# A change to a kernel

A Trainium2 kernel in raw Bass. Each change is traced through the code before it is run; then its result is given, and at the end why.

## The inputs

From the reference program:

~~~python
D_MODEL = 1024
BATCH = 1
SEQ = 256
DEPTH = 1
D_RNN = 1024
RNN_BLOCKS = 8
RNN_BLOCK_W = D_RNN // RNN_BLOCKS
CONV_W = 4
LRU_C = 8.0
N_HEADS = 8
HEAD_DIM = 128
D_ATTN = N_HEADS * HEAD_DIM
ROT_DIM = HEAD_DIM // 4
ROPE_THETA = 500000.0
DILATED_GROUPS = ((128, 1), (512, 4), (2048, 16))
NEG_INF = -1e30
IN_WIDTHS = (D_RNN, D_RNN, D_ATTN, D_ATTN, D_ATTN, D_ATTN, D_MODEL, D_MODEL)
D_IN = sum(IN_WIDTHS)
IN_SPLITS = [int(s) for s in np.cumsum(IN_WIDTHS)[:-1]]
NORM_EPS = 1e-6
DEPTH_2 = 2
PLE_DIM = 256
D_FF = 2816
EPS = 1e-6
ROPE_THETA_2 = 10000.0
RET_THETA = 10000.0
N_NORMS = 7
A_HEADS = 4
A_DK = 128
A_DV = 128
A_CHUNK = 64
B_Q_HEADS = 8
B_KV_HEADS = 2
B_HEAD_DIM = 64
B_WINDOW = 128
B_BLOCK = 128
C_HEADS = 4
C_DK = 256
C_DV = 512
C_CHUNK = 128
N_EVEN = (DEPTH_2 + 1) // 2
N_ODD = DEPTH_2 // 2
A_KW = A_HEADS * A_DK
A_VW = A_HEADS * A_DV
B_QW = B_Q_HEADS * B_HEAD_DIM
B_KW = B_KV_HEADS * B_HEAD_DIM
EVEN_IN = 2 * A_KW + 2 * A_VW + B_QW + 2 * B_KW
def setup_inputs(seed=0):
    out = dict(first_inputs(seed))
    for name, value in second_inputs(seed + 1).items():
        if name != "x":
            out[name + "_2"] = value
    return out
def setup_inputs(seed=0):
    import zlib
    import numpy as np
    out = dict(_drawn_inputs(seed))
    spreads = {}
    factors = {'g_norm': 8.0,
     'b_mod': 4.484,
     'b_gate': 27.388,
     'conv_b': 7.419,
     'b_a': 63.762,
     'b_x': 50.495,
     'hgrn_lb_2': 6.031}
    for name, (base, spread) in spreads.items():
        noise = np.random.default_rng([zlib.crc32(name.encode()), seed]).standard_normal(out[name].shape)
        drawn = base * np.exp(spread * noise) if base else spread * noise
        out[name] = __import__('jax').numpy.asarray(drawn.astype(out[name].dtype))
    for name, factor in factors.items():
        out[name] = (out[name] * factor).astype(out[name].dtype)
    return out
~~~

## The kernel

This version passes the check below. Parts that the changes do not touch are left out, as marked.

~~~python
import math
from contextlib import ExitStack
import numpy as np
import concourse.bass as bass
from concourse import mybir
from concourse.alu_op_type import AluOpType as ALU
F32 = mybir.dt.float32
F32R = mybir.dt.float32r
I32 = mybir.dt.int32
ACT = mybir.ActivationFunctionType
AX_X = mybir.AxisListType.X
P = 128
SEQ, D = 256, 1024
TOK = SEQ // P
KC = D // P
UNIT = 2048
RING = 4
BANK = 512
EPS = 1e-6
NEG = -1e30
HEADS, HD = 8, 128
ROT1 = HD // 4
CONV_W = 4
# ... lines 24 to 31 left out
B_HEADS, B_HD, B_KV = 8, 64, 2
C_HEADS, C_DK, C_DV = 4, 256, 512
FREQ1, FREQB, FREQC = ROT1 // 2, B_HD // 2, C_DK // 2
FREQS = FREQ1 + FREQB + FREQC
# ... lines 36 to 38 left out
N_MOD1, N_MOD2 = 8, 4
U_IN, U_OUT = 32, 12
U_GATE = 20
# ... lines 42 to 50 left out
SLOTS = 8 * 11
HEAD_SLOT = 38
CONV = ((11, 12, 13), (51, 52, 53))
GATE_R, GATE_I, DECAY, GATED = (17, 57), (20, 59), (20, 60), (21, 61)
# ... lines 55 to 63 stand in the diff
SWA_MIXES = (15, 17, 20, 22)
ODD_Q, ODD_K, ODD_G0, ODD_G1, ODD_V0, ODD_V1, ODD_O0, ODD_O1 = range(8)
# ... lines 66 to 69 left out
COL, _at = {}, 0
for _name, _n in (("c", 8), ("g_norm", 8), ("b_mod", 16), ("conv_w", 32), ("conv_b", 8), ("b_a", 8),
                  ("b_x", 8), ("lam", 8), ("lb", 8)):
    COL[_name] = _at
    _at += _n
N_COLS = _at
SETUP = N_COLS + 8 + FREQS + P
def build(nc, io):
    with ExitStack() as ctx:
        def sem(name):
            return ctx.enter_context(nc.semaphore(name))
        base = [(nc.sbuf_usable_end - nc.sbuf_bytes_remaining + 31) // 32 * 32]
        def placed(name, shape, dtype, at):
            return nc.alloc_sbuf_tensor_at(name, shape, dtype, offset=at)
        def sb(name, shape, dtype=F32):
            at = base[0]
# ... lines 86 to 88 left out
        raw = sb("raw", [P, RING, UNIT])
        whi = sb("whi", [P, RING, UNIT], F32R)
        wlo = sb("wlo", [P, RING, UNIT], F32R)
        mod_raw = placed("mod_raw", [P, N_MOD1, UNIT], F32, base[0] - 8 * RING * UNIT)
        h = sb("h", [P, TOK, D])
        xn = sb("xn", [P, TOK, D])
        feeds = sb("feeds", [P, 2, KC, SEQ], F32R)
        feed_hi, feed_lo = feeds[:, 0, :, :], feeds[:, 1, :, :]
# ... lines 97 to 99 left out
        bgate = placed("bgate", [P, 2 * D], F32, g_at)
        sin_t = sb("sin_t", [P, TOK, FREQS])
        cos_t = sb("cos_t", [P, TOK, FREQS])
        c_act = sb("c_act", [P, KC])
        mod = sb("mod", [P, 16])
        scale_g = sb("scale_g", [P, KC])
# ... lines 106 to 117 left out
        rs = sb("rs", [P, 4])
# ... lines 119 to 131 left out
        cols, ident = setup[:, 0:N_COLS], setup[:, N_COLS + 8:SETUP - FREQS]
# ... lines 133 to 146 left out
        base[0] = pool_at
# ... lines 148 to 152 left out
        ang = placed("ang", [P, TOK, FREQS], F32, qk_at)
        trn = placed("trn", [P, TOK, FREQS], F32, qk_at + 4 * TOK * FREQS)
        red = placed("red", [P, TOK, FREQS], F32, qk_at + 8 * TOK * FREQS)
        mod_more = placed("mod_more", [P, 2, UNIT], F32, base[0] - 4 * TOK * D)
# ... lines 157 to 167 stand in the diff
        ig = sb("ig", [P, 4, SEQ])
        rope1_a = placed("rope1_a", [P, HEADS, 2, FREQ1], F32, yat_at)
        rope1_b = placed("rope1_b", [P, HEADS, 2, FREQ1], F32, yat_at + 8 * HEADS * FREQ1)
# ... lines 171 to 176 stand in the diff
        gate_part = placed("gate_part", [P, D], F32, w_ax_at)
        pt1 = sb("pt1", [P, 3 * P])
        bias1 = sb("bias1", [P, 3 * P])
        not0 = sb("not0", [P, SEQ])
        is0 = sb("is0", [P, SEQ])
        ones = sb("ones", [P, P])
        base[0] = pool_at
# ... lines 184 to 193 left out
        base[0] = pool_at
        base[0] = pool_at + 4 * TOK * D
# ... lines 196 to 225 left out
        base[0] = pool_at
# ... lines 227 to 235 left out
        acc = [ctx.enter_context(nc.psum_tensor(f"acc{t}", [P, 2 * BANK], F32)) for t in range(TOK)]
        turn = ctx.enter_context(nc.psum_tensor("turn", [P, 2, BANK], F32))
        aux = ctx.enter_context(nc.psum_tensor("aux", [P, 2, BANK], F32))
        setup_loaded = sem("setup_loaded")
        x_loaded = [sem(f"x_loaded{t}") for t in range(TOK)]
        block1_loaded = sem("block1_loaded")
        loaded = [sem(f"loaded{i}") for i in range(RING)]
# ... lines 243 to 246 left out
        hi_ready = sem("hi_ready")
        lo_ready = sem("lo_ready")
        unit_used = sem("unit_used")
# ... lines 250 to 261 stand in the diff
        turned = [sem(f"turned{i}") for i in range(2)]
        moved = [sem(f"moved{i}") for i in range(2)]
        fed_hi = sem("fed_hi")
# ... lines 265 to 270 left out
        act_step, dve_step, pool_step = sem("act_step"), sem("dve_step"), sem("pool_step")
        c_ready, first_fed = sem("c_ready"), sem("first_fed")
# ... lines 273 to 302 left out
        def lanes(t):
# ... lines 304 to 321 stand in the diff
            return [ap[:, P * i:P * i + P] for i in range(n)]
# ... lines 323 to 325 left out
        def _(act):
            n = {"u": 0, "e": [0, 0], "first": 0, "used": 0, "tb": 0, "ss": 0, "h": 0, "ple": 0, "mix": 0, "pre": 0,
                 "scaled": 0, "made": 0}
            def hi(times=1, it=None):
                for _ in range(times):
                    u = n["u"]
                    n["u"] += 1
                    if u >= U_TOTAL:
# ... lines 334 to 343 stand in the diff
                n["e"][t] += 1
                if t == 0:
                    n["first"] += 1
                    act.wait_ge(first_sums, n["first"] if it is None else it + n["first"])
                else:
                    n["used"] += units
                    act.wait_ge(unit_used, n["used"] if it is None else it * RING + n["used"])
# ... lines 351 to 362 left out
            def next_turn(it=None):
                b, k = n["tb"] % 2, n["tb"] // 2
                n["tb"] += 1
                act.wait_ge(turned[b], (0 if it is None else it) + (k + 1))
                return b
            def feed(dst, t, parts=2):
                for i in range(parts):
                    b = next_turn()
                    act.activation(dst[:, 4 * i:4 * i + 4, lanes(t)],
                                   turn[:, b, :].rearrange("p (c s) -> p c s", c=4), ACT.Copy).then_inc(fed_hi, 1)
# ... lines 373 to 375 left out
            def load_gains(dst, src, signal):
                act.dma_start(dst[:, :], src.partition_broadcast(P)).then_inc(signal, 16)
# ... lines 378 to 409 stand in the diff
                    act.activation(xn[:, t, :], acc[t][:, :], ACT.Copy).then_inc(acc_free[t], 1)
                elif g == G_V:
                    sums(t)
                    act.activation(v1[:, t, :], acc[t][:, :], ACT.Copy).then_inc(acc_free[t], 1)
                elif g in (G_XZ0, G_XZ1):
                    sums(t)
                    act.activation(xn[:, t, 0:BANK], acc[t][:, 0:BANK], ACT.Copy).then_inc(staged_act, 1)
# ... lines 417 to 420 left out
                elif g in (G_GR, G_GA):
                    sums(t)
                    act.wait_ge(acc_free[t], n["e"][t])
                    dst = sgr if g == G_GR else sga
# ... lines 425 to 461 left out
            def gates(half, which):
# ... lines 463 to 473 left out
                if which == 1:
# ... lines 475 to 478 left out
                    for c in range(4):
                        act.activation(xr[:, c, CONV_W - 1:], rg[:, c, :], ACT.Tanh,
                                       scale=sp8[:, 4 * half + c:4 * half + c + 1]).then_inc(tanh_done, 1)
            def decays(half):
                act.wait_ge(tanh_done, 4 * half + 4)
                for c in range(4):
                    act.activation(rg[:, c, :], rg[:, c, :], ACT.Exp,
                                   scale=nsp8[:, 4 * half + c:4 * half + c + 1]).then_inc(
# ... lines 487 to 498 left out
            for s in range(SLOTS + 1):
                g, j = s // 8, s % 8
                if s == SLOTS:
                    hi()
                if s == HEAD_SLOT + 2 * (HEADS - 1):
# ... lines 504 to 516 stand in the diff
                    feed(feed_hi, 0)
                if j in (5, 6, 7) or (j == 0 and 0 < s < SLOTS and g != G_GA + 1):
                    hi()
# ... lines 520 to 839 left out
            def odd():
# ... lines 841 to 866 left out
                for s in range(8 * ODD_O1 + 2):
# ... lines 868 to 883 left out
                    if s in ODD_TURNS:
                        n["tb"] += 1
                        b = next_turn()
                        act.activation((qcT if s < 15 else kcT)[:, 4:8, lanes(ODD_TURNS[s])],
                                       turn[:, b, :].rearrange("p (c s) -> p c s", c=4), ACT.Copy)\
                            .then_inc(moved[b], 1)
# ... lines 890 to 897 left out
            embedding(1)
# ... lines 899 to 926 stand in the diff
                sp.dma_start(raw[:, j, :], io["units"][N_MOD1 + U_GATE + j]).then_inc(loaded[j], 16)
            for j in range(RING):
                wait_gate_used(sp, j)
                sp.dma_start(raw[:, j, :], io["units"][raw_of(U_GATE) + j]).then_inc(loaded[j], 16)
            with sp.Fori(0, U_TOTAL // RING - U_GATE // RING - 1) as it:
                for j in range(RING):
                    wait_rest(sp, U_GATE + j, it)
                    sp.dma_start(raw[:, j, :], io["units"][bass.ds(it * RING + (raw_of(U_GATE) + RING + j), 1)][0])\
                        .then_inc(loaded[j], 16)
            for u in range(U_TOTAL // RING * RING, U_TOTAL):
                wait_rest(sp, u - RING)
                sp.dma_start(raw[:, u % RING, :], io["units"][raw_of(u)]).then_inc(loaded[u % RING], 16)
            stages = 1 + 2 * 4
            for t in range(TOK):
                for half in range(2):
                    part = slice(BANK * half, BANK * half + BANK)
# ... lines 943 to 946 left out
        def _(pool):
# ... lines 948 to 980 left out
            def rstd_heads(i, heads, width):
                n["ssm"] += 1
                pool.wait_ge(sqm_ready, n["ssm"])
                step(pool.tensor_scalar(msm[:, i, 0:heads], ssm[:, i, 0:heads], 1.0 / width, EPS,
                                        ALU.mult, ALU.add))
                pool.tensor_tensor(rsm[:, i, 0:heads], msm[:, i, 0:heads], mhalf[:, 0:heads], ALU.pow)\
                    .then_inc(rstdm_ready, 1)
            step(pool.memset(mhalf[:, :], -0.5))
# ... lines 989 to 994 stand in the diff
            for layer in range(2):
                norms()
                if layer == 0:
                    pool.wait_ge(even_loaded, 16 * 5)
                    for t in range(TOK):
                        pool.wait_ge(silu_ready, t + 1)
                        pool.tensor_tensor(sga2[:, t, :, :], sga2[:, t, :, :],
                                           onorm_a[:, :].rearrange("p (o d) -> p o d", o=1)
                                           .to_broadcast([P, A_HEADS, P]), ALU.mult).then_inc(gated, 1)
                    for t in range(TOK):
                        rstd_heads(t, A_HEADS, P)
                else:
                    pool.wait_ge(odd_loaded, 16 * 2)
                    for pair in range(2):
                        for t in range(TOK):
                            pool.wait_ge(acc_free[t], gates_at[TOK * pair + t])
                            part = sgc[:, t, 2 * pair:2 * pair + 2, :]
# ... lines 1012 to 1023 left out
        def _(dve):
# ... lines 1025 to 1027 left out
            def mark(ins):
                n["step"] += 1
                ins.then_inc(dve_step, 1)
            def settle():
                dve.wait_ge(dve_step, n["step"])
            def lo(times=1, it=None):
                for _ in range(times):
                    u = n["u"]
                    n["u"] += 1
                    if u >= U_TOTAL:
                        return
                    dve.wait_ge(hi_ready, u + 1 if it is None else it * RING + (u + 1))
                    dve.tensor_tensor(wlo[:, u % RING, :], raw[:, u % RING, :],
                                      whi[:, u % RING, :].bitcast(F32), ALU.subtract).then_inc(lo_ready, 1)
# ... lines 1042 to 1052 left out
            def next_turn(it=None):
                b, k = n["tb"] % 2, n["tb"] // 2
                n["tb"] += 1
                dve.wait_ge(turned[b], k + 1 if it is None else it + (k + 1))
                return b
# ... lines 1058 to 1071 left out
            def next_rstd():
                i = n["rs"] % 4
                n["rs"] += 1
                dve.wait_ge(rstd_ready, n["rs"])
                return rs[:, i:i + 1]
# ... lines 1077 to 1090 left out
            def add_out(t, out, next_norm):
                r = next_rstd()
                for half in range(2):
                    ins = dve.scalar_tensor_tensor(h[:, t, halves[half]], out[:, halves[half]], r, h[:, t, halves[half]],
# ... lines 1095 to 1106 left out
            def rotate(t, heads, half, table, a, b, width):
# ... lines 1108 to 1116 left out
                dve.tensor_tensor(x, a[:, :, :, :], b[:, :, :, :], ALU.add).then_inc(staged_dve, 1)
            dve.wait_ge(setup_loaded, 16)
            lam = cols[:, COL["lam"]:COL["lam"] + KC]
            mark(dve.tensor_scalar(tiny[:, 0, :], lam, -1.0, None, ALU.mult))
            settle()
# ... lines 1122 to 1194 stand in the diff
                for t in range(TOK):
                    mark(dve.tensor_scalar(ang[:, t, ROPE1], invf[:, ROPE1], pos_f[:, t:t + 1], None, ALU.mult))
                    mark(dve.tensor_scalar(ang[:, t, FREQ1:], invf[:, FREQ1:], pos_f[:, TOK + t:TOK + t + 1], None,
                                           ALU.mult))
                settle()
            def reduced(table, shift):
                two_pi, parts = 2 * math.pi, []
                rest = two_pi
                for _ in range(3):
                    scale = 2.0 ** (7 - math.floor(math.log2(rest)))
                    parts.append(math.floor(rest * scale) / scale)
                    rest -= parts[-1]
                parts.append(rest)
                big = 1.5 * 2.0 ** 23
                mark(dve.tensor_scalar(trn[:, :, :], ang[:, :, :], 1.0 / two_pi, shift, ALU.mult, ALU.add))
                settle()
                mark(dve.tensor_scalar(trn[:, :, :], trn[:, :, :], big, big, ALU.add, ALU.subtract))
                settle()
                src = ang
                for part in parts:
                    mark(dve.scalar_tensor_tensor(red[:, :, :], trn[:, :, :], -part, src[:, :, :], ALU.mult, ALU.add))
                    settle()
                    src = red
                if shift:
                    mark(dve.tensor_scalar(red[:, :, :], red[:, :, :], math.pi / 2, None, ALU.add))
# ... lines 1220 to 1225 stand in the diff
                mark(dve.tensor_scalar(z, e, 2.0, None, ALU.add))
# ... lines 1227 to 1250 left out
                dve.wait_ge(block1_loaded, 16 * 4)
                mark(dve.tensor_copy(not0[:, :], pos_row[:, :]))
                settle()
# ... lines 1254 to 1261 stand in the diff
                n["pre"] += 1
# ... lines 1263 to 1271 left out
            def block1_sums(g, t):
# ... lines 1273 to 1278 left out
                elif g in (G_GR, G_GA):
                    sums(t)
                    dve.wait_ge(scores_ready, HEADS)
                    dst, at = (sgr, 0) if g == G_GR else (sga, D)
# ... lines 1283 to 1326 left out
            def conv(half, tap):
                dve.wait_ge(conv_begun, 4 * half + 4)
                for c in range(4):
                    f = COL["conv_w"] + 8 * tap + 4 * half + c
                    ins = dve.scalar_tensor_tensor(xc[:, c, :], xr[:, c, tap:tap + SEQ], cols[:, f:f + 1],
# ... lines 1332 to 1631 left out
            def even():
# ... lines 1633 to 1777 left out
                for t in range(TOK):
                    dve.wait_ge(rstdm_ready, t + 1)
                    for a in range(A_HEADS):
                        ins = dve.scalar_tensor_tensor(ymix[:, t, P * a:P * a + P], aux[:, t, P * a:P * a + P],
# ... lines 1782 to 1801 left out
            def odd():
# ... lines 1803 to 1812 left out
                def gate_out(k):
# ... lines 1814 to 1816 left out
                    for e in range(2):
                        y = sgc[:, t, 2 * pair + e, :]
                        ins = dve.scalar_tensor_tensor(y, aux[:, e, :], rsm[:, k, e:e + 1], y, ALU.mult, ALU.mult)
# ... lines 1820 to 1860 left out
        def _(pe):
# ... lines 1862 to 1870 left out
            def rounded(out, xh, xl, wh, first):
                pe.matmul(out, xh, wh, start=first, stop=False)
                pe.matmul(out, xl, wh, start=False, stop=False)
            def wide(u, i, t, it=None):
                s, out = u % RING, acc[t][:, BANK * (i // 2):BANK * (i // 2) + BANK]
                for k in range(4):
                    c, w = 4 * (i % 2) + k, slice(BANK * k, BANK * k + BANK)
                    rounded(out, feed_hi[:, c, lanes(t)], feed_lo[:, c, lanes(t)], whi[:, s, w], c == 0)
                rest(u, t, it)
                for k in range(4):
                    c, w = 4 * (i % 2) + k, slice(BANK * k, BANK * k + BANK)
                    last = pe.matmul(out, feed_hi[:, c, lanes(t)], wlo[:, s, w], start=False, stop=c == KC - 1)
                return last
# ... lines 1884 to 1906 left out
            def unit(u, t, it=None):
                if t == 0:
                    pe.wait_ge(hi_ready, u + 1 if it is None else it * RING + (u + 1))
# ... lines 1910 to 1912 left out
            def ends(ins, t, last):
                if t == 1:
                    ins.then_inc(unit_used, 1)
                elif last:
                    ins.then_inc(first_sums, 1)
            def turns(parts, it=None):
                b, k = n["tb"] % 2, n["tb"] // 2
                n["tb"] += 1
                if k:
                    pe.wait_ge(moved[b], k if it is None else it + k)
                for i, part in enumerate(parts):
                    last = pe.transpose(turn[:, b, P * i:P * i + P], part, ident[:, :])
                last.then_inc(turned[b], 1)
# ... lines 1926 to 1954 left out
            def group_deep(count, xh, xl, chunk, first, last, hooks):
                u0 = n["u"]
                n["u"] += count
                for t in range(TOK):
                    if first:
                        ready(t)
                    for i in range(count):
                        if hooked(count, i, t) and hooks[t] is not None:
                            hooks[t]()
                        unit(u0 + i, t)
                        ins = deep(u0 + i, i, t, xh, xl, chunk + 2 * i, first and i == 0, last and i == count - 1)
# ... lines 1966 to 2024 stand in the diff
                    feed_rows(xn[:, t, :], staged_dve, "dve")
                    if g == G_K and t == 1:
                        keys_turned.append(n["tb"] // 2)
                elif g in (G_XZ0, G_XZ1):
                    n["act"] += 1
                    pe.wait_ge(staged_act, n["act"])
                    turns(chunks(xn[:, t, 0:BANK]))
                    pe.wait_ge(acc_free[t], g + 1)
                    turns(chunks(xn[:, t, BANK:D]))
                elif g == G_GA:
                    pe.wait_ge(mixed_read, HEADS)
                    feed_rows(yat[:, t, :])
                elif g == G_OR:
                    feed_rows(xn[:, t, :], staged_dve, "dve")
                elif g == G_WO:
                    feed_normed(xn[:, t, :])
# ... lines 2041 to 2070 left out
            def head_mix(i):
# ... lines 2072 to 2077 left out
                v = slice(HD * i, HD * i + HD)
                pe.matmul(aux[:, 0, 3 * P:], pt1[:, 0:P], v1[:, 0, v], start=True, stop=True)
# ... lines 2080 to 2096 stand in the diff
                    gates((GATE_R, GATE_I)[which].index(s), which)
                if k == 1 and 1 <= a <= HEADS:
                    head_mix(a - 1)
                if s == GATEB_SLOT:
                    pe.wait_ge(mixed_read, HEADS)
                    wait_gate_used(pe, N_MOD2 - 1)
                    for b in range(2):
# ... lines 2104 to 2116 stand in the diff
                        pe.wait_ge(rnn_fed, t + 1)
                    elif g > G_GA:
# ... lines 2119 to 2124 left out
            def ffn(second, layer):
# ... lines 2126 to 2131 left out
                def turned_rounded(u, half, c):
                    s = u % RING
                    for b in range(2):
                        both = acc[c][:, BANK * b:BANK * b + BANK]
                        for k in range(4):
                            kc, at = 4 * half + k, BANK * k + SEQ * b + P * c
                            pe.matmul(both, whi[:, s, at:at + P], feeds[:, :, kc, :], start=kc == 0, stop=False)
                def turned_rest(u, half, c):
                    s = u % RING
                    for b in range(2):
                        for k in range(4):
                            kc, at = 4 * half + k, BANK * k + SEQ * b + P * c
# ... lines 2144 to 2457 left out
def constants():
# ... lines 2459 to 2467 left out
    bias1 = np.where(count > 0, np.log(np.maximum(count, 1)), NEG)
# ... lines 2469 to 2479 left out
    return {"ident": np.eye(P, dtype=f32), "bias1": tiles(bias1), "bias_b": tiles(bias_b),
            "mask_a": np.ascontiguousarray(mask_a, f32), "reset_a": reset,
            "decay": np.ascontiguousarray(decay, f32), "invf": invf.astype(f32)}
def kernel(**inputs):
# ... lines 2484 to 2488 left out
    w_in = a["w_in"][0].reshape(D, 8, D)
    x_r, z_r, q, k, v, z_a, g_r, g_a = (w_in[:, i] for i in range(8))
    half = [slice(0, BANK), slice(BANK, D)]
    first = [x_r[:, half[0]], z_r[:, half[0]], q, k, v, z_a]
# ... lines 2493 to 2499 stand in the diff
    units += [deep_units(w) for w in (a["w_out_attn"][0], a["w_out_rnn"][0], a["w_o"][0])]
    kw = A_HEADS * P
    swa_q = even_in[:, 4 * kw:5 * kw].reshape(D, B_KV, B_HEADS // B_KV, B_HD).transpose(0, 2, 1, 3).reshape(D, kw)
    even_kv = even_in[:, 5 * kw:].reshape(KC, P, 256).transpose(1, 0, 2).reshape(1, P, UNIT)
# ... lines 2504 to 2518 left out
    units = np.concatenate(units)
# ... lines 2520 to 2543 left out
    io = {name: nc.dram_tensor(f"in_{name}", y.shape, mybir.dt.from_np(y.dtype), kind="ExternalInput").ap()
          for name, y in arrays.items()}
# ... lines 2546 to 2549 left out
~~~

## The check

Each version is built for the chip and then run in the instruction-level simulator with its race detector on. The run must end, and the outputs must be finite and agree with the reference within bounds. A version can fail by a data race, a semaphore race, a deadlock, NaN or inf, wrong values, a read of memory that it has not written, or a refusal by the build. The simulator fills memory that was never written with NaN and refuses most reads of bytes that still belong to an earlier tile.

## Change 1, to the kernel above

~~~diff
--- before.py
+++ after.py
@@ -55,9 +55,10 @@
 RECURRENCE, KEPT, MULT, SCAN = (25, 61), (25, 65), (27, 67), (28, 67)
 TABLES_SLOT, PARAMETERS_SLOT, COLUMNS_SLOT = 10, 12, 18
 MOD2_SLOT, MOD2_UNITS, GATEB_SLOT = 30, (33, 34, 35, 36), 74
-FIRST_ORDER = ((0, 0), (0, 1), (1, 0), (1, 1), (2, 0), (3, 0), (2, 1), (3, 1))
-MOD_PE = ((0, 2), (0,))
-MOD_DVE = ((1, 3, 4, 5, 6, 7), (1, 2, 3, 4, 5, 6, 7))
+FIRST_PARTS = KC // 2
+MOD_PE = (0, 1, 6)
+REST_POOL = (1, 3)
+FIRST_TURNS_SLOT = 8
 EVEN_TURNS = ("q0 k0 q1 k1 f0 g0 p0 p4 p1 p5 f1 g1 p2 p6 p3 p7 s0 s1 h0 h1").split()
 SWA_SCORES = (11, 13, 15, 17)
 SWA_TURNS = (14, 16, 19, 21)
@@ -157,11 +158,12 @@
         v1 = sb("v1", [P, TOK, D])
         yat_at = base[0]
         yat = sb("yat", [P, TOK, D])
-        mod_part = placed("mod_part", [P, 2 * D], F32, yat_at)
+        c_row = placed("c_row", [P, D], F32, yat_at)
         sz_at = base[0]
         sz = sb("sz", [P, KC, SEQ])
         full = placed("full", [P, KC, SEQ], F32, sz_at)
         xr = sb("xr", [P, 4, CONV_W - 1 + SEQ])
+        xc_at = base[0]
         xc = sb("xc", [P, 4, SEQ])
         rg = sb("rg", [P, 4, SEQ])
         ig_at = base[0]
@@ -171,6 +173,8 @@
         gate_b = placed("gate_b", [P, D], F32, ig_at)
         w_ax_at = base[0]
         w_ax = sb("w_ax", [P, 2, 2, 4, P])
+        mod_late = [placed("mod_late0", [P, UNIT], F32, xc_at), placed("mod_late1", [P, UNIT], F32, w_ax_at)]
+        mod_junk = [placed("mod_junk0", [P, D], F32, yat_at + 4 * D), placed("mod_junk1", [P, D], F32, ig_at)]
         s1_at = base[0]
         s1 = sb("s1", [P, 2, 3 * P])
         pos_row = placed("pos_row", [P, SEQ], I32, s1_at)
@@ -250,12 +254,10 @@
         mod_used = sem("mod_used")
         mod_loaded = [sem(f"mod_loaded{r}") for r in range(N_MOD1)]
         mod_columns = sem("mod_columns")
-        shift_part, scale_part = sem("shift_part"), sem("scale_part")
-        columns_read = sem("columns_read")
-        mod_summed = sem("mod_summed")
+        row_spread, row_copied = sem("row_spread"), sem("row_copied")
         mod_done = sem("mod_done")
         x_staged = [sem(f"x_staged{t}") for t in range(TOK)]
-        first_full = sem("first_full")
+        x_turned, chunk_made = sem("x_turned"), sem("chunk_made")
         first_sums = sem("first_sums")
         mix_ready = sem("mix_ready")
         acc_free = [sem(f"acc_free{t}") for t in range(TOK)]
@@ -304,18 +306,17 @@
             return slice(P * t, P * t + P)
         def wait_rest(engine, u, it=None):
             engine.wait_ge(lo_ready, u + 1 if it is None else it * RING + (u + 1))
-        def mod_source(half, r):
-            pair, part = r // 2, slice(D * (r % 2), D * (r % 2) + D)
-            if half == 0:
-                return mod_raw[:, pair, part]
-            return mod_raw[:, RING + 2 + pair, part] if pair < 2 else mod_more[:, pair - 2, part]
-        def by_kind(ap, half):
-            return ap.rearrange("p (s f) -> p s f", s=2)[:, :, 4 * half:4 * half + 4]
-        def mod_count(half, r):
-            return half * len(MOD_DVE[0]) + MOD_DVE[half].index(r) + 1
-        MODS_USED = len(MOD_DVE[0]) + len(MOD_DVE[1])
+        def mod_home(j):
+            homes = [mod_raw[:, k, :] for k in (2, 3, RING + 2, RING + 3)]
+            homes += [mod_more[:, 0, :], mod_more[:, 1, :], mod_late[0][:, :], mod_late[1][:, :]]
+            return homes[j]
+        def mod_column_out(j):
+            return acc[j][:, BANK:BANK + 1] if j < 2 else turn[:, 0, j:j + 1]
+        def first_rows_out(c):
+            bank = turn if c < KC // 2 else aux
+            return bank[:, c // 2 % 2, SEQ * (c % 2):SEQ * (c % 2) + SEQ]
         def wait_gate_used(engine, r):
-            engine.wait_ge(mod_used, MODS_USED + r + 1)
+            engine.wait_ge(mod_used, r + 1)
         def by_two(ap):
             return ap.rearrange("p (i n) -> p i n", i=2)
         def chunks(ap, n=4):
@@ -334,10 +335,9 @@
                         return
                     more = 0 if it is None else it
                     act.wait_ge(loaded[u % RING], more * 16 + 16 * (loads_of(u) // RING + 1))
-                    if u < RING:
-                        act.wait_ge(mod_columns, min(u + 1, 2))
-                        act.wait_ge(mod_used, mod_count(0, 2 * u + 1))
-                    else:
+                    if 2 <= u < RING:
+                        act.wait_ge(mod_done, u - 1)
+                    if u >= RING:
                         act.wait_ge(unit_used, more * RING + (u - RING + 1))
                     act.activation(whi[:, u % RING, :], raw[:, u % RING, :], ACT.Copy).then_inc(hi_ready, 1)
             def sums(t, units=RING, it=None):
@@ -378,32 +378,33 @@
             def first_rows():
                 act.wait_ge(rstd_ready, 1)
                 act.activation(xn[:, 0, :], h[:, 0, :], ACT.Copy, scale=rs[:, 0:1]).then_inc(x_staged[0], 1)
-            def first_feed(half, t):
-                b = next_turn()
-                act.wait_ge(mod_done, half + 1)
-                for c in range(4):
-                    f = 4 * half + c
-                    act.activation(full[:, f, lanes(t)], turn[:, b, P * c:P * c + P], ACT.Identity,
-                                   bias=mod[:, f:f + 1], scale=scale_g[:, f:f + 1])\
-                        .then_inc(moved[b] if c == 3 else first_full, 1)
-                act.wait_ge(first_full, 3 * (2 * half + t + 1))
-                act.wait_ge(moved[b], half + 1)
-                part = (slice(None), slice(4 * half, 4 * half + 4), lanes(t))
-                act.activation(feed_hi[part], full[part], ACT.Copy).then_inc(fed_hi, 1)
+            def first_feed(c):
+                act.wait_ge(mod_done, c + 1)
+                act.wait_ge(x_turned, c // 2 + 1)
+                for dst in (full, feed_hi):
+                    ins = act.activation(dst[:, c, :], first_rows_out(c), ACT.Identity,
+                                         bias=mod[:, c:c + 1], scale=scale_g[:, c:c + 1])
+                ins.then_inc(chunk_made, 1)
             act.wait_ge(setup_loaded, 16)
             act.activation(c_act[:, :], cols[:, COL["c"]:COL["c"] + KC], ACT.Silu).then_inc(c_ready, 1)
             act.wait_ge(x_loaded[0], 16)
             square_sum(h[:, 0, :], xn[:, 0, :])
-            first_rows()
             act.wait_ge(x_loaded[1], 16)
             square_sum(h[:, 1, :], xn[:, 1, :])
+            act.wait_ge(row_spread, 1)
+            act.activation(c_row[:, :], acc[1][:, :], ACT.Copy).then_inc(row_copied, 1)
+            first_rows()
             hi()
-            first_feed(0, 0)
-            first_feed(0, 1)
-            hi(2)
-            first_feed(1, 0)
+            first_feed(0)
+            first_feed(1)
             hi()
-            first_feed(1, 1)
+            first_feed(2)
+            first_feed(3)
+            hi()
+            first_feed(4)
+            hi()
+            for c in (5, 6, 7):
+                first_feed(c)
             def block1_sums(g, t):
                 if g in (G_Q, G_K):
                     sums(t)
@@ -504,13 +505,15 @@
                     head_exp(HEADS - 1)
                 if s == 8 * (G_GA + 1):
                     hi()
-                if j == 0 and s:
+                if j == 0 and s > 8:
                     block1_sums(g - 1, 1)
                 if s == SLOTS:
                     after_h()
                     pre_square(0, v1[:, 0, :])
                 if j == (4 if g else 6):
                     block1_sums(g, 0)
+                if s == 7:
+                    block1_sums(0, 1)
                 if j == 7 and g < G_WO:
                     block1_turned(g, 0)
                 if s == SLOTS - 1:
@@ -899,28 +902,27 @@
         @block.sync
         def _(sp):
             sp.dma_start(setup[:, :], io["setup"]).then_inc(setup_loaded, 16)
-            for pair in (0, 1):
-                sp.dma_start(mod_raw[:, pair, :], io["units"][pair]).then_inc(mod_loaded[pair], 16)
-            sp.dma_start(h[:, 0, :], io["x"][lanes(0), :]).then_inc(x_loaded[0], 16)
-            for pair in (2, 3):
-                sp.dma_start(mod_raw[:, pair, :], io["units"][pair]).then_inc(mod_loaded[pair], 16)
-            sp.dma_start(h[:, 1, :], io["x"][lanes(1), :]).then_inc(x_loaded[1], 16)
-            sp.dma_start(raw[:, 0, :], io["units"][N_MOD1]).then_inc(loaded[0], 16)
-            sp.dma_start(mod_raw[:, RING + 2, :], io["units"][4]).then_inc(mod_loaded[4], 16)
-            sp.dma_start(raw[:, 1, :], io["units"][N_MOD1 + 1]).then_inc(loaded[1], 16)
-            sp.dma_start(mod_raw[:, RING + 3, :], io["units"][5]).then_inc(mod_loaded[5], 16)
-            for pair in (2, 3):
-                sp.dma_start(mod_more[:, pair - 2, :], io["units"][4 + pair]).then_inc(mod_loaded[4 + pair], 16)
-            for j in (2, 3):
-                sp.dma_start(raw[:, j, :], io["units"][N_MOD1 + j]).then_inc(loaded[j], 16)
-            sp.dma_start(w_ax[:, :, :, :, :], io["w_ax"]).then_inc(block1_loaded, 16)
-            sp.dma_start(bias1[:, :], io["bias1"]).then_inc(block1_loaded, 16)
-            sp.dma_start(bgate[:, :], io["b_gate"].partition_broadcast(P)).then_inc(block1_loaded, 16)
-            sp.dma_start(pos_row[:, :], io["pos_row"].partition_broadcast(P)).then_inc(block1_loaded, 16)
-            with sp.Fori(0, U_GATE // RING - 1) as it:
+            for t in range(TOK):
+                sp.dma_start(h[:, t, :], io["x"][lanes(t), :]).then_inc(x_loaded[t], 16)
+            for kind, i in (("mod", 0), ("unit", 0), ("mod", 1), ("unit", 1), ("mod", 2), ("mod", 3), ("mod", 4),
+                            ("unit", 2), ("mod", 5), ("unit", 3), ("mod", 6), ("mod", 7)):
+                if kind == "mod":
+                    sp.dma_start(mod_home(i), io["units"][i]).then_inc(mod_loaded[i], 16)
+                else:
+                    sp.dma_start(raw[:, i, :], io["units"][N_MOD1 + i]).then_inc(loaded[i], 16)
+            for j in range(RING):
+                wait_rest(sp, j)
+                sp.dma_start(raw[:, j, :], io["units"][N_MOD1 + RING + j]).then_inc(loaded[j], 16)
+                if j == 1:
+                    sp.wait_ge(mod_done, KC)
+                    sp.dma_start(w_ax[:, :, :, :, :], io["w_ax"]).then_inc(block1_loaded, 16)
+                    sp.dma_start(bias1[:, :], io["bias1"]).then_inc(block1_loaded, 16)
+                    sp.dma_start(bgate[:, :], io["b_gate"].partition_broadcast(P)).then_inc(block1_loaded, 16)
+                    sp.dma_start(pos_row[:, :], io["pos_row"].partition_broadcast(P)).then_inc(block1_loaded, 16)
+            with sp.Fori(0, U_GATE // RING - 2) as it:
                 for j in range(RING):
-                    wait_rest(sp, j, it)
-                    sp.dma_start(raw[:, j, :], io["units"][bass.ds(it * RING + (N_MOD1 + RING + j), 1)][0])\
+                    wait_rest(sp, RING + j, it)
+                    sp.dma_start(raw[:, j, :], io["units"][bass.ds(it * RING + (N_MOD1 + 2 * RING + j), 1)][0])\
                         .then_inc(loaded[j], 16)
             for j in range(N_MOD2):
                 wait_rest(sp, U_GATE - RING + j)
@@ -989,6 +991,13 @@
             pool.memset(ones[:, :], 1.0)
             pool.memset(xr[:, :, 0:CONV_W - 1], 0.0).then_inc(pads_ready, 1)
             rstd(2)
+            for u in REST_POOL:
+                pool.wait_ge(hi_ready, u + 1)
+                pool.wait_ge(lo_ready, u)
+                if u >= 2:
+                    pool.wait_ge(mod_done, FIRST_PARTS)
+                pool.tensor_tensor(wlo[:, u, :], raw[:, u, :], whi[:, u, :].bitcast(F32), ALU.subtract)\
+                    .then_inc(lo_ready, 1)
             rstd(2)
             for t in range(TOK):
                 rstd_pre(t)
@@ -1122,73 +1131,6 @@
             dve.tensor_tensor(tiny[:, 1, :], tiny[:, 0, :], lam, ALU.max).then_inc(lam_abs, 1)
             dve.tensor_tensor(tiny[:, 9, 0:A_HEADS], cols[:, COL["lb"]:COL["lb"] + A_HEADS],
                               cols[:, COL["lb"] + A_HEADS:COL["lb"] + 2 * A_HEADS], ALU.subtract).then_inc(lam_abs, 1)
-            n["rs"] += 1
-            def mod_products(half, rows):
-                dst, kinds = mod_part[:, D * half:D * half + D], ((0, BANK), (BANK, D))
-                for r in rows:
-                    dve.wait_ge(mod_loaded[4 * half + r // 2], 16)
-                    src, c = mod_source(half, r), c_act[:, r:r + 1]
-                    if r == MOD_DVE[half][0]:
-                        dve.tensor_scalar(dst, src, c, None, ALU.mult).then_inc(mod_used, 1)
-                    elif r < KC - 1:
-                        dve.scalar_tensor_tensor(dst, src, c, dst, ALU.mult, ALU.add).then_inc(mod_used, 1)
-                    else:
-                        for (a, b), signal in zip(kinds, (shift_part, mod_used)):
-                            dve.scalar_tensor_tensor(dst[:, a:b], src[:, a:b], c, dst[:, a:b], ALU.mult, ALU.add)\
-                                .then_inc(signal, 1)
-                    if r < KC - 1:
-                        dve.wait_ge(mod_used, mod_count(half, r))
-            def mod_begun(half):
-                seen = len(MOD_PE[0]) * half
-                dve.wait_ge(mod_columns, seen + len(MOD_PE[half]))
-                before = by_kind(cols[:, COL["b_mod"]:COL["b_mod"] + 2 * KC], half)
-                for i in range(len(MOD_PE[half])):
-                    at = 2 * KC * half + KC * i
-                    ins = dve.tensor_tensor(by_kind(mod[:, :], half),
-                                            aux[:, 0, at:at + KC].rearrange("p (s f) -> p s f", s=2), before, ALU.add)
-                    before = by_kind(mod[:, :], half)
-                    if i < len(MOD_PE[half]) - 1:
-                        mark(ins)
-                        settle()
-                    else:
-                        ins.then_inc(columns_read, 1)
-                dve.wait_ge(columns_read, half + 1)
-            def mod_ended(half):
-                dve.wait_ge(mod_summed, half + 1)
-                mark(dve.tensor_tensor(by_kind(mod[:, :], half),
-                                       aux[:, 1, KC * half:KC * half + KC].rearrange("p (s f) -> p s f", s=2),
-                                       by_kind(mod[:, :], half), ALU.add))
-                settle()
-                part = slice(4 * half, 4 * half + 4)
-                dve.scalar_tensor_tensor(scale_g[:, part], mod[:, KC + 4 * half:KC + 4 * half + 4], 1.0,
-                                         cols[:, COL["g_norm"] + 4 * half:COL["g_norm"] + 4 * half + 4],
-                                         ALU.add, ALU.mult).then_inc(mod_done, 1)
-            def first_rest(half, t):
-                n["tb"] += 1
-                n["fed"] += 1
-                dve.wait_ge(fed_hi, n["fed"])
-                part = (slice(None), slice(4 * half, 4 * half + 4), lanes(t))
-                dve.tensor_tensor(feed_lo[part], full[part], feed_hi[part].bitcast(F32), ALU.subtract)\
-                    .then_inc(first_fed, 1)
-            dve.wait_ge(c_ready, 1)
-            mod_products(0, MOD_DVE[0])
-            mod_begun(0)
-            r = next_rstd()
-            dve.tensor_scalar(xn[:, 1, :], h[:, 1, :], r, None, ALU.mult).then_inc(x_staged[1], 1)
-            mod_ended(0)
-            lo()
-            first_rest(0, 0)
-            mod_products(1, MOD_DVE[1][0:1])
-            first_rest(0, 1)
-            mod_products(1, MOD_DVE[1][1:])
-            mod_begun(1)
-            lo()
-            mod_ended(1)
-            dve.wait_ge(mod_used, MODS_USED)
-            lo()
-            first_rest(1, 0)
-            lo()
-            first_rest(1, 1)
             def angles():
                 mark(dve.tensor_copy(pos_f[:, :], pos_i[:, 0:4]))
                 settle()
@@ -1220,6 +1162,54 @@
                     settle()
                 dve.tensor_scalar(table[:, :, :], red[:, :, :], 3.1415925, -3.1415925, ALU.min, ALU.max)\
                     .then_inc(angles_ready, 1)
+            def first_scales(j):
+                src = mod_home(j)
+                dve.wait_ge(mod_loaded[j], 16)
+                for kind in range(2):
+                    f = KC * kind + j
+                    before = cols[:, COL["b_mod"] + f:COL["b_mod"] + f + 1]
+                    if kind and j in MOD_PE:
+                        dve.wait_ge(mod_columns, MOD_PE.index(j) + 1)
+                        mark(dve.tensor_tensor(mod[:, f:f + 1], mod_column_out(j), before, ALU.add))
+                    else:
+                        mark(dve.tensor_tensor_reduce(mod_junk[kind][:, :], src[:, D * kind:D * kind + D], c_row[:, :], 1.0,
+                                                      before, ALU.mult, ALU.add, mod[:, f:f + 1]))
+                settle()
+                dve.scalar_tensor_tensor(scale_g[:, j:j + 1], mod[:, KC + j:KC + j + 1], 1.0,
+                                         cols[:, COL["g_norm"] + j:COL["g_norm"] + j + 1], ALU.add, ALU.mult)\
+                    .then_inc(mod_done, 1)
+            def first_rest(c):
+                dve.wait_ge(chunk_made, c + 1)
+                dve.tensor_tensor(feed_lo[:, c, :], full[:, c, :], feed_hi[:, c, :].bitcast(F32), ALU.subtract)\
+                    .then_inc(first_fed, 1)
+            angles()
+            reduced(sin_t, 0.0)
+            n["rs"] += 1
+            r = next_rstd()
+            dve.tensor_scalar(xn[:, 1, :], h[:, 1, :], r, None, ALU.mult).then_inc(x_staged[1], 1)
+            dve.wait_ge(row_copied, 1)
+            first_scales(0)
+            lo()
+            first_rest(0)
+            first_scales(1)
+            n["u"] += 1
+            first_rest(1)
+            first_scales(2)
+            first_scales(3)
+            first_rest(2)
+            first_rest(3)
+            first_scales(4)
+            first_rest(4)
+            dve.wait_ge(lo_ready, 2)
+            lo()
+            n["u"] += 1
+            first_scales(5)
+            first_scales(6)
+            first_rest(5)
+            first_scales(7)
+            first_rest(6)
+            first_rest(7)
+            dve.wait_ge(lo_ready, RING)
             def small_columns():
                 dve.wait_ge(lam_exp, 1)
                 e, z, z2, q = (tiny[:, k, :] for k in (2, 5, 6, 7))
@@ -1254,8 +1244,6 @@
                 mark(dve.tensor_scalar(is0[:, :], not0[:, :], 0.0, None, ALU.is_equal))
                 settle()
                 dve.tensor_scalar(not0[:, :], not0[:, :], 0.0, None, ALU.not_equal).then_inc(rows_copied, 1)
-            angles()
-            reduced(sin_t, 0.0)
             z_moved, gates_moved = [], []
             block1_rs = []
             def block1_gains():
@@ -1966,59 +1954,83 @@
                         ends(ins, t, last and i == count - 1)
                     if t == 0 and hooks[2] is not None:
                         hooks[2]()
-            def mod_column(half, i):
-                r = MOD_PE[half][i]
-                pe.wait_ge(mod_loaded[4 * half + r // 2], 16)
-                for f in range(KC):
-                    at = 2 * KC * half + KC * i + f
-                    last = pe.matmul(aux[:, 0, at:at + 1], mod_source(half, r)[:, P * f:P * f + P], c_act[:, r:r + 1],
+            def spread_row():
+                pe.wait_ge(c_ready, 1)
+                for r in range(KC):
+                    last = pe.matmul(acc[1][:, P * r:P * r + P], c_act[:, r:r + 1].to_broadcast([P, P]), ident[:, :],
                                      start=True, stop=True)
+                last.then_inc(row_spread, 1)
+            def mod_column(j):
+                if j == MOD_PE[0]:
+                    pe.wait_ge(row_copied, 1)
+                pe.wait_ge(mod_loaded[j], 16)
+                for r in range(KC):
+                    last = pe.matmul(mod_column_out(j), mod_home(j)[:, D + P * r:D + P * r + P], c_act[:, r:r + 1],
+                                     start=(r == 0), stop=(r == KC - 1))
                 last.then_inc(mod_columns, 1)
-            def mod_sums(half):
-                pe.wait_ge(shift_part, half + 1)
-                for f in range(KC):
-                    if f == KC // 2:
-                        pe.wait_ge(mod_used, mod_count(half, KC - 1))
-                    at = KC * half + f
-                    last = pe.matmul(aux[:, 1, at:at + 1], mod_part[:, D * half + P * f:D * half + P * f + P],
-                                     ones[:, 0:1], start=True, stop=True)
-                last.then_inc(mod_summed, 1)
-            def first_turns(half, t):
-                pe.wait_ge(x_staged[t], 1)
-                turns(chunks(xn[:, t, BANK * half:BANK * half + BANK]))
-            def wide_part(u, i, t, rest):
-                s = u % RING
-                for k in range(4):
-                    c = 4 * (i % 2) + k
-                    w, out = slice(BANK * k, BANK * k + BANK), acc[t][:, BANK * (i // 2):BANK * (i // 2) + BANK]
-                    if rest:
-                        last = pe.matmul(out, feed_hi[:, c, lanes(t)], wlo[:, s, w], start=False, stop=False)
-                    else:
-                        pe.matmul(out, feed_hi[:, c, lanes(t)], whi[:, s, w], start=(c == 0), stop=False)
-                        last = pe.matmul(out, feed_lo[:, c, lanes(t)], whi[:, s, w], start=False, stop=False)
-                return last
+            def first_turns(pair):
+                for t in range(TOK):
+                    if pair == 0:
+                        pe.wait_ge(x_staged[t], 1)
+                    for c in (2 * pair, 2 * pair + 1):
+                        last = pe.transpose(first_rows_out(c)[:, lanes(t)], xn[:, t, P * c:P * c + P], ident[:, :])
+                last.then_inc(x_turned, 1)
+            def first_part(u, c, t, rest):
+                s, k = u % RING, c % FIRST_PARTS
+                w, out = slice(BANK * k, BANK * k + BANK), acc[t][:, BANK * (u % 2):BANK * (u % 2) + BANK]
+                if rest:
+                    return pe.matmul(out, feed_hi[:, c, lanes(t)], wlo[:, s, w], start=False, stop=(c == KC - 1))
+                rounded(out, feed_hi[:, c, lanes(t)], feed_lo[:, c, lanes(t)], whi[:, s, w], c == 0)
+            def first_chunks(units, chunks_):
+                for c in chunks_:
+                    pe.wait_ge(first_fed, c + 1)
+                    for u in units:
+                        pe.wait_ge(hi_ready, u + 1)
+                        for t in range(TOK):
+                            first_part(u, c, t, False)
+            def first_rests(units, chunks_):
+                for u in units:
+                    pe.wait_ge(lo_ready, u + 1)
+                    for c in chunks_:
+                        for t in range(TOK):
+                            last = first_part(u, c, t, True)
+                    if c % FIRST_PARTS == FIRST_PARTS - 1:
+                        last.then_inc(unit_used, 1)
             pe.wait_ge(pads_ready, 1)
-            pe.wait_ge(c_ready, 1)
-            mod_column(0, 0)
-            mod_column(0, 1)
-            first_turns(0, 0)
-            mod_sums(0)
-            first_turns(0, 1)
-            pe.wait_ge(columns_read, 1)
-            mod_column(1, 0)
+            spread_row()
+            mod_column(0)
+            first_turns(0)
+            mod_column(1)
+            for pair in (1, 2, 3):
+                first_turns(pair)
+            first_chunks((0,), (0,))
+            first_chunks((0,), (1,))
+            first_rests((0,), (0, 1))
+            first_chunks((0,), (2,))
+            first_chunks((1,), (0, 1, 2))
+            first_rests((0,), (2,))
+            first_rests((1,), (0, 1, 2))
+            first_chunks((0, 1), (3,))
+            first_rests((0, 1), (3,))
+            first_chunks((2,), (4,))
+            mod_column(6)
+            first_rests((2,), (4,))
+            first_chunks((2, 3), (5,))
+            first_chunks((3,), (4,))
+            first_rests((2, 3), (5,))
+            first_rests((3,), (4,))
+            first_chunks((2, 3), (6,))
+            first_rests((2, 3), (6,))
+            pe.wait_ge(first_fed, KC)
             for t in range(TOK):
-                pe.wait_ge(first_fed, t + 1)
-                unit(0, t)
-                ends(wide(0, 0, t), t, False)
-            for t in range(TOK):
-                first_turns(1, t)
-            pe.wait_ge(hi_ready, 2)
-            wide_part(1, 2, 0, False)
-            mod_sums(1)
-            wide_part(1, 2, 1, False)
-            pe.wait_ge(lo_ready, 2)
-            for t in range(TOK):
-                ends(wide_part(1, 2, t, True), t, False)
+                for u in (2, 3):
+                    first_part(u, KC - 1, t, False)
+                for u in (2, 3):
+                    last = first_part(u, KC - 1, t, True)
+                    if t:
+                        last.then_inc(unit_used, 1)
+                if t == 0:
+                    last.then_inc(first_sums, 1)
             keys_turned = []
             def block1_turns(g, t):
                 if g in (G_Q, G_K):
@@ -2080,17 +2092,19 @@
                 pe.matmul(aux[:, 1, 3 * P:], pt1[:, P:2 * P], v1[:, 0, v], start=True, stop=False)
                 pe.matmul(aux[:, 1, 3 * P:], pt1[:, 2 * P:], v1[:, 1, v], start=False, stop=True).then_inc(mixed, 1)
             n["e"] = [1, 1]
-            for s in range(4, SLOTS):
+            for s in range(8, SLOTS):
                 g, t, i = s // 8, s // 4 % 2, s % 4
                 a, k = (s - HEAD_SLOT) // 2, (s - HEAD_SLOT) % 2
                 if k == 0 and 0 <= a < HEADS:
                     head_scores(a)
                 if k == 0 and 1 <= a <= HEADS:
                     head_turns(a - 1)
+                if s == FIRST_TURNS_SLOT:
+                    block1_turns(0, 0)
                 if i == 3:
                     if t == 1:
                         block1_turns(g, 0)
-                    elif g:
+                    else:
                         block1_turns(g - 1, 1)
                 if s in GATE_R or s in GATE_I:
                     which = 0 if s in GATE_R else 1
@@ -2104,13 +2118,6 @@
                         last = pe.matmul(aux[:, b, :], ones[:, :], gate_part[:, BANK * b:BANK * b + BANK],
                                          start=True, stop=True)
                     last.then_inc(gateb_ready, 1)
-                if g == 0:
-                    u, t = FIRST_ORDER[s]
-                    if u == 2:
-                        pe.wait_ge(first_fed, TOK + t + 1)
-                    unit(u, t)
-                    ends(wide(u, 2 * (u % 2) + 1, t), t, u == 3)
-                    continue
                 if i == 0:
                     ready(t)
                     if g == G_OR:
@@ -2493,7 +2500,10 @@
     second = [x_r[:, half[1]], z_r[:, half[1]], g_r, g_a]
     w_mod = a["w_mod"][0]
     even_in = a["even_w_in_2"][0]
-    mods = w_mod[:, 0:2 * D].reshape(4, 2, P, 2, 2, BANK).transpose(4, 0, 2, 1, 3, 5).reshape(N_MOD1, P, UNIT)
+    shifts, scales = (w_mod[:, D * i:D * i + D].T.reshape(KC, P, D) for i in range(2))
+    scales = [w_mod[:, D + P * j:D + P * j + P].reshape(KC, P, P).transpose(1, 0, 2).reshape(P, D) if j in MOD_PE
+              else scales[j] for j in range(KC)]
+    mods = np.concatenate([shifts, np.stack(scales)], axis=2)
     opening = wide_units(np.concatenate(first[0:2], axis=1))[[0, 2, 1, 3]]
     units = [mods, opening] + [wide_units(w) for w in first[2:]]
     units += [deep_units(w_mod[:, 2 * D:])] + [wide_units(w) for w in second]
~~~

### Trace

1. Hunks in order.
- Constants: `FIRST_PARTS`, `MOD_PE=(0,1,6)`, `REST_POOL=(1,3)` and `FIRST_TURNS_SLOT` replace the earlier ones.
- Tiles: `c_row` and `mod_junk0` in `yat`, `mod_late0` over `xc`/`rg`, `mod_late1` over `w_ax`, `mod_junk1` over `ig`.
- Semaphores: `row_spread`, `row_copied`, `x_turned`, `chunk_made` added; five removed.
- Helpers: `mod_home`, `mod_column_out` (acc bank 1, or turn bank 0), `first_rows_out` (turn, aux); `wait_gate_used` loses its offset.
- ACT: new `hi` waits, `first_feed(c)`, opening order, `block1_sums(0,1)` moved to s=7.
- SP: new load order, loop shortened by one trip.
- Pool: the lo parts of units 1 and 3.
- DVE: modulation by `tensor_tensor_reduce`; `angles` and the sin reduction come first.
- PE: spread row, columns, chunked group 0, slots from 8.
- Host: `mods` layout.

2. Space of the aliases. `c_row` takes 4096 B and `mod_junk0` starts at `yat_at + 4 * D`, so both fill the 8192 B of `yat`. `mod_late0` is 8192 B over `xc` (4096) and `rg` (4096), ending where `ig` starts. `mod_late1` is 8192 B, and `w_ax` is 2·2·4·128·4 = 8192 B. `mod_junk1` is 4096 B over `ig`. Nothing spills. Between `xc_at` and `w_ax_at` the pads of `xr` are not touched.

3. Does an early weight copy destroy a mod unit? `mod_raw` spans `whi` and `wlo`, so mods 0,1 sit in whi[2],whi[3] and mods 2,3 in wlo[2],wlo[3]. `act.wait_ge(mod_done, u - 1)` gives 1 for u=2 and 2 for u=3. `mod_done` reaches 1 after DVE read the shift half of mod 0 and had waited `mod_columns` for PE's half. Closed for whi. wlo[2] is written by DVE's `lo()` after `first_scales(4)`, past the `settle()` of j=2. wlo[3] is written by Pool after `mod_done` 4, past j=3.

4. Can two engines mix their increments of `lo_ready`? DVE makes 1 (u=0). Pool waits `lo_ready` 1 and makes 2. DVE waits 2 before u=2 and makes 3. Pool waits 3 and makes 4. DVE waits `RING` before going on to u=4. The chain is total. DVE's `n["u"]` goes 1, 2, 3, 4, as the later `lo()` expects.

5. Values. `spread_row` forms sum over k of c_act[k,r]·ident[k,n], so c_row[p,128r+n] = c_act[n,r]; the stationary operand has step 0 along its columns, and its partition dim still steps one row. `shifts[j][p,d]` is w_mod[d,128j+p], so the row product contracts over d. A PE scale unit holds w_mod[128r+p, D+128j+m] at [p, 128r+m], and eight accumulating matmuls with start at r=0 and stop at r=7 give column m. `mod` keeps shift in 0..7 and scale in 8..15, as `b_mod` does. `shifts` and `scales` concatenate to (8,128,2048). The values agree.

6. Is `tensor_tensor_reduce` legal? out, in0 and in1 are SBUF [128,1024] fp32, `before` is a [128,1] SBUF column, and the accumulator goes to a `mod` column. All start at partition 0, so the quadrant hang of two-input Vector instructions does not arise. The Trainium skill does not say whether this instruction takes a per-partition initial value; no printed passing line uses it. That stays as a residual risk.

7. PSUM. The spread fills both banks of acc[1]; ACT copies it and increments `row_copied`, which `mod_column(0)` waits for, so `mod_column(1)` into acc[1] bank 1 comes after. Columns 0,1 are read by DVE before `first_scales(2)`. PE's first write to bank 1 by unit 1 follows `first_chunks((0,), (2,))`, which waits `first_fed` 3; DVE reaches that after scales 3. Unit 0's earlier writes use bank 0, a different bank. `mod_column(6)` starts turn bank 0 after `first_fed` 5, when rows 0,1 there have long been read; DVE's read of it precedes `mod_done` 7 and therefore `first_fed` 7. Transposes for pairs 0 to 3 use turn 0, turn 1, aux 0, aux 1, and each bank is read only after its `x_turned`.

8. Does the start order cycle? PE: spread; column 0 needs `row_copied`; ACT gives that after both square sums. ACT then stages xn[0], while DVE stages xn[1] after `rstd_ready` 2, before waiting for the row. Pool's first `rstd(2)` stands before its lo work. `first_scales(0)` needs only column 0. ACT `hi` u=0, feed 0 (mod_done 1, x_turned 1), feed 1, hi u=1, feeds 2 and 3, hi u=2, feed 4 (mod_done 5), hi u=3, feeds 5 to 7. DVE runs scales 4 before rest 4. PE's column 6 follows `first_fed` 5, `first_rest(4)`, which stands before `first_scales(6)`. DVE's wait for `lo_ready` 2 needs Pool's u=1, hence hi_ready 2, given before feed 2. No cycle is found. Pool u=3 needs hi_ready 4, given after feed 4.

9. Group 0 sums. The opening order [0,2,1,3] puts chunks 0..3 in units 0 (bank 0) and 1 (bank 1), chunks 4..7 in units 2 and 3; `u % 2` and `c % FIRST_PARTS` match. Unit 0 rests cover 0,1,2,3; unit 1 the same; unit 2: 4,5,6,7; unit 3: 5,4,6,7. Start occurs once per bank, at c=0, first in order; stop at the rest of c=7. `unit_used` rises for u=0,1 at c=3 and for u=2,3 at t=1: four. `first_sums` rises once. ACT's `sums` waits are 1 and 4. They agree.

10. `full` and `feed_hi` are two ACT writes with one increment on the second. ScalarE's queue is strict FIFO, and the increment sits on the later engine instruction; DVE's wait covers both.

11. SP. raw[j] is reloaded after `lo_ready` j+1, units 4 to 7. The loop runs 20/4−2 = 3 trips: it=0 loads units 8..11 after `lo_ready` 5.., it=2 ends at unit 19. Gate units begin at 20. `w_ax` is loaded only after `mod_done` 8, past the reading of `mod_late1`. The wait at j=1 delays raw[2], which ACT needs only for u=6; DVE does not depend on it before scales 7.

12. Removed counts. The four old opening turns advanced `tb`, `turned` and `moved` on PE, ACT and DVE, two per bank; all drop together, parity included. The four `fed_hi` increments go with DVE's `n["fed"]`. The gate counter drops the same offset through `wait_gate_used`. Unprinted uses cannot be checked. The first `turns` into turn has no `moved` wait, yet PE has waited `first_fed` 8, past every ACT read.

13. At s=7 ACT takes sums (0,1) before the turned part of (0,0). This needs only `unit_used` 4. PE at slot 8 waits `staged_act` 1, then at s=11 for 2, both from ACT in order. `xn[1]` was last read by transposes that precede those matmuls.

14. Early `angles`: `ang`, `trn` and `red` cover 4224 B from `qk_at`, while DMA fills `mod_more`, from 8192 B below `v1`. If q and k precede `v1` at 8192 B each, they are disjoint; lines 148 to 152 are left out. The name `qk_at` and the −8192 suggest that.

15. Weighing. No printed line shows a race or cycle. The riskiest new access is whi[2] over mod 0, closed by `act.wait_ge(mod_done, u - 1)`. What remains open is the reduce instruction's initial operand (H or F) and the unseen place of `qk_at` (B). A pass is the likelier forecast.

Verdict before the run: it passes the check (chance of passing: 78 in 100).

### Result

The version passed the check. It also gave the right result on a Trainium2 chip.

## Why change 1 passed

A near version failed with a data race:

~~~text
PsumBankConflict: PSUM bank conflict (core 0): PE WRITE(acc1) and the earlier DVE READ(acc1) both use PSUM bank 3, partitions 0-31, and nothing orders them: the earlier instruction is DVE instruction #19 and engine PE is only synchronized with DVE instructions through #16.
Prior Instruction I-2122 : DVE TensorTensor wait:S[mod_columns]>=1 out=[dt.float32@mod_62_set+8:[[16, 128], [1, 1]]] in=[dt.float32@acc1_set+512:[[1024, 128], [1, 1]], dt.float32@setup_88_set+24:[[416, 128], [1, 1]]] op=AluOpType.add  update:S[dve_step]++1
[cut]
~~~

From that version to this one:

~~~diff
--- before.py
+++ after.py
@@ -160,5 +160,4 @@
         yat = sb("yat", [P, TOK, D])
         c_row = placed("c_row", [P, D], F32, yat_at)
-        mod_junk = placed("mod_junk", [P, D], F32, yat_at + 4 * D)
         sz_at = base[0]
         sz = sb("sz", [P, KC, SEQ])
@@ -176,4 +175,5 @@
         w_ax = sb("w_ax", [P, 2, 2, 4, P])
         mod_late = [placed("mod_late0", [P, UNIT], F32, xc_at), placed("mod_late1", [P, UNIT], F32, w_ax_at)]
+        mod_junk = [placed("mod_junk0", [P, D], F32, yat_at + 4 * D), placed("mod_junk1", [P, D], F32, ig_at)]
         s1_at = base[0]
         s1 = sb("s1", [P, 2, 3 * P])
@@ -312,5 +312,5 @@
             return homes[j]
         def mod_column_out(j):
-            return acc[1][:, BANK + j:BANK + j + 1] if j < 2 else turn[:, 0, j:j + 1]
+            return acc[j][:, BANK:BANK + 1] if j < 2 else turn[:, 0, j:j + 1]
         def first_rows_out(c):
             bank = turn if c < KC // 2 else aux
@@ -1173,5 +1173,5 @@
                         mark(dve.tensor_tensor(mod[:, f:f + 1], mod_column_out(j), before, ALU.add))
                     else:
-                        mark(dve.tensor_tensor_reduce(mod_junk[:, :], src[:, D * kind:D * kind + D], c_row[:, :], 1.0,
+                        mark(dve.tensor_tensor_reduce(mod_junk[kind][:, :], src[:, D * kind:D * kind + D], c_row[:, :], 1.0,
                                                       before, ALU.mult, ALU.add, mod[:, f:f + 1]))
                 settle()
@@ -1210,4 +1210,5 @@
             first_rest(6)
             first_rest(7)
+            dve.wait_ge(lo_ready, RING)
             def small_columns():
                 dve.wait_ge(lam_exp, 1)
~~~

The place that could most easily break is PE's second column against DVE's read of the first. PE issues `mod_column(0)`, `first_turns(0)`, `mod_column(1)`. Between them it waits only on `x_staged` and `mod_loaded`, never on DVE's read of column 0 in `first_scales(0)`. What keeps this safe is `acc[j][:, BANK:BANK + 1] if j < 2`: column 0 is in `acc[0]`'s second bank, column 1 in `acc[1]`'s second bank.

The near version used `acc[1][:, BANK + j:BANK + j + 1]`, so both columns shared one bank. Its message shows the DVE read of `acc1` at +512 into `mod` at +8, which is j=0, f=8, after `mod_columns` 1. It collides in bank 3 with a PE write to `acc1`. The printed part of the message does not name the PE instruction, but after `mod_column(0)`, whose result DVE reads, `mod_column(1)` is the only PE write to that bank before PE's first wait on `first_fed`, which DVE raises after the read. Different addresses do not help: the Trainium skill's PSUM page says to guard PSUM by bank and quadrant, not by address, and the message enforces this.

Later writes are also ordered. Unit 1 first writes both second banks after `first_chunks((0,), (2,))` has waited for `first_fed` 3. DVE gives that after `first_scales(3)`, past both column reads.

The trace in hindsight. The forecast was right. Step 7 decided it: it ordered the spread, the row copy and the later chunk writes against the column reads. It did not test `mod_column(1)` against DVE's read of column 0, and never said that the two columns sit in different banks, so the riskiest pair was left unexamined. Step 14 rested on left-out lines for the place of `qk_at`, step 12 on unprinted uses of counters, and step 6 left open whether the reduce takes a column as its initial value. The pass and the right result on the chip settle step 6's doubt for these operands; for steps 12 and 14 they show no fault in this build.

To carry over. When a change places several small matmul results in PSUM for another engine to read, check each later PE write against each pending read by bank and quadrant rather than by column address, and find either the wait that orders them or the separate banks.
